# A change to a kernel

A Trainium2 kernel in raw Bass. Each change is traced through the code before it is run; then its result is given, and at the end why.

## The inputs

From the reference program:

~~~python
D_MODEL = 1024
BATCH = 1
SEQ = 512
DEPTH = 2
N_MIXERS = 2
EXPAND = 2
D_INNER = EXPAND * D_MODEL
CONV_WIDTH = 31
CONV_IN_PROJ = 3 * D_INNER
RET_HEADS = 4
RET_QK_DIM = D_MODEL // RET_HEADS
RET_V_DIM = D_INNER // RET_HEADS
RET_IN_PROJ = 2 * RET_HEADS * RET_QK_DIM + 2 * D_INNER
CHUNK = 128
ROPE_BASE = 10000.0
EPS = 1e-6
N_CONV_LAYERS = (DEPTH + 1) // 2
N_RET_LAYERS = DEPTH // 2
_first_inputs = first_inputs
_narrow_inputs = first_inputs
CTX_LEN = 256
GRID_W = 64
HEAD_DIM = 64
N_HEADS = 8
N_KV_HEADS = 2
GQA = N_HEADS // N_KV_HEADS
ATTN_WIDTH = N_HEADS * HEAD_DIM
KV_WIDTH = N_KV_HEADS * HEAD_DIM
WINDOW = 128
ATTN_BLOCK = 128
ATTN_SCALE = HEAD_DIM ** -0.5
CONV_WIDTH_2 = D_MODEL // 4
GM_WIDTH = D_MODEL // 4
GM_GROUPS = 4
GM_HEAD = GM_WIDTH // GM_GROUPS
MIX_WIDTH = ATTN_WIDTH + CONV_WIDTH_2 + GM_WIDTH
IN_WIDTH = ATTN_WIDTH + 2 * KV_WIDTH + 3 * CONV_WIDTH_2 + 2 * GM_WIDTH
N_GROUPS = 4
EXP_PER_GROUP = 8
TOP_K = 2
D_EXPERT = D_MODEL // 2
def setup_inputs(seed=0):
    out = dict(first_inputs(seed))
    for name, value in second_inputs(seed + 1).items():
        if name != "x":
            out[name + "_2"] = value
    return out
def setup_inputs(seed=0):
    import zlib
    import numpy as np
    out = dict(_drawn_inputs(seed))
    spreads = {}
    factors = {'attn_sink_2': 8.0, 'gm_bs_2': 8.0, 'b_rg_2': 5.139, 'b_re_2': 5.978}
    for name, (base, spread) in spreads.items():
        noise = np.random.default_rng([zlib.crc32(name.encode()), seed]).standard_normal(out[name].shape)
        drawn = base * np.exp(spread * noise) if base else spread * noise
        out[name] = __import__('jax').numpy.asarray(drawn.astype(out[name].dtype))
    for name, factor in factors.items():
        out[name] = (out[name] * factor).astype(out[name].dtype)
    return out
~~~

## The kernel

This version passes the check below. Parts that the changes do not touch are left out, as marked.

~~~python
from contextlib import ExitStack
import concourse.bass as bass
import numpy as np
from concourse import mybir
ALU = mybir.AluOpType
ACT = mybir.ActivationFunctionType
AX = mybir.AxisListType
F32 = mybir.dt.float32
I32 = mybir.dt.int32
P = 128
D = 1024
KD = D // P
S = 512
C = 256
TX, TC = S // P, C // P
T = TX + TC
DI = 2 * D
KI = DI // P
# ... lines 19 to 29 left out
CW = 512
CHUNK = KD * CW
BIG = 1e30
LAYERS = 2
RING = 0
FREE2 = 3 * CHUNK
XRES = 6 * CHUNK
TAB = XRES + T * D
TAB_N = 1088
# ... lines 39 to 45 stand in the diff
V_CW, V_LNG, V_LNB, V_CN, V_RN, V_C, V_SC, V_GB = 0, 512, 528, 544, 552, 560, 576, 588
V_N = 596
V_SINK, V_RB, V_ST = 596, 612, 700
# ... lines 49 to 74 left out
def build(nc, a, out, stop=None):
    ctx = ExitStack()
    with ctx:
        arena = ctx.enter_context(nc.sbuf_tensor("arena", [P, ARENA], F32))
        psum = ctx.enter_context(nc.psum_tensor("psum", [P, 8 * 512], F32))
        made = {}
        def sem(name):
            if name not in made:
                made[name] = ctx.enter_context(nc.semaphore(name))
            return made[name]
        def mem(at, n, parts=P):
            return arena[0:parts, at:at + n]
        def mem3(at, n, m, parts=P):
            return arena[0:parts, at:at + n * m].rearrange("p (n m) -> p n m", n=n)
        def bank(b, n=512, at=0):
            return psum[:, b * 512 + at:b * 512 + at + n]
        def bcast(ap, parts=P):
            return ap.partition_broadcast(parts)
        ident = mem(TAB + T_ID, P)
        tri = mem(TAB + T_TRI, P)
# ... lines 95 to 101 stand in the diff
        c_c = W0
        c_up = [mem(W0 + 8192 + 544 * k, 544) for k in range(2)]
        c_acc = [[mem(W0 + 9280 + 1024 * k + 512 * j, S) for j in range(2)] for k in range(2)]
        c_sg = [mem(W0 + 11328 + 512 * k, S) for k in range(2)]
        c_sum = mem(W0 + 12352, S)
        c_sq = mem(W0 + 12864, S)
        c_mean = mem(W0 + 13376, S)
        c_rstd = mem(W0 + 13888, S)
        c_tmp = [mem(W0 + 14400 + 512 * k, S) for k in range(2)]
# ... lines 111 to 119 stand in the diff
        r_g = W0 + 8192
        r_xn = mem3(W0, TX, D)
        r_decay = mem3(W0 + 16384, RH, S)
        r_cos, r_sin = mem(XRES + TX * D, S), mem(XRES + TX * D + S, S)
        r_t = [mem(XRES + TX * D + 1024 + 512 * k, S) for k in range(2)]
        r_pos = mem(FREE2 + CHUNK, S)
        r_posf, r_ang = mem(FREE2 + CHUNK + 512, S), mem(FREE2 + CHUNK + 1024, S)
        r_n = [mem(FREE2 + CHUNK + 1536 + 512 * k, S) for k in range(2)]
        r_s = [mem(FREE2 + o, S - P * j) for j, o in enumerate((0, 512, 896, 1152))]
        r_on = mem3(FREE2 + 1280, TX, RV)
        r_junk = mem(FREE2 + 3328, RV)
        f_g = mem(W0, D)
        b_hxT = mem3(FREE2, KD, T * P)
        b_hx = mem3(FREE2 + 6144, T, D)
        b_att = mem3(FREE2, AH // 2, T * P)
        b_gmT = mem3(FREE2 + 3072, 2, T * P)
        b_qT = mem3(FREE2 + 6144, AH // 2, T * P)
        b_kT = mem3(FREE2 + 9216, KVH, T * P)
        b_cv = mem3(FREE2 + 10752, 2, T * P)
        b_mod = [mem(W0 + D * j, D) for j in range(6)]
        b_ln = [mem(W0 + 6144 + D * j, D) for j in range(2)]
# ... lines 141 to 152 left out
        b_tmp = mem(W0 + 8192, D)
        o_wr = W0 + 9216
        b_wr = mem3(o_wr, KD, NG + E)
# ... lines 156 to 162 left out
        g_n = [mem(SMALL + V_ST + 264 + 8 * l, 8).bitcast(I32) for l in range(LAYERS)]
# ... lines 164 to 172 left out
        m_xs = [mem(W0 + 2048 + D * j, D) for j in range(2)]
        m_xsT = [mem3(W0 + 4096 + D * j, KD, P) for j in range(2)]
        m_sg, m_h = mem(W0 + 8192, DE), mem(W0 + 8704, DE)
        m_hT = mem3(W0 + 9216, KE, P)
        m_y = [mem(W0 + 13824 + D * j, D) for j in range(2)]
        m_gi = [mem(W0 + 16784 + 8 * j, 1).bitcast(I32) for j in range(2)]
        m_si = [mem(W0 + 16800 + 8 * j, 1).bitcast(I32) for j in range(2)]
        c_y = [mem3(FREE2 + 2048 * t if t < 3 else W0 + 10240 + 2048 * (t - 3), 2, D) for t in range(T)]
        def full(l):
            return list(range(T)) if l == 0 else list(range(TX))
        NBL = [2 * len(full(l)) * P // P + E for l in range(LAYERS)]
        moe_in = [nc.dram_tensor(f"moe_in{l}", (len(full(l)) * P, D), F32, kind="Internal").ap() for l in range(LAYERS)]
        slot_tok = [nc.dram_tensor(f"slot_tok{l}", ((NBL[l] + 2) * P, 2), I32, kind="Internal").ap()
                    for l in range(LAYERS)]
        moe_out = [nc.dram_tensor(f"moe_out{l}", (2 * len(full(l)) * P, D), F32, kind="Internal").ap()
                   for l in range(LAYERS)]
# ... lines 189 to 199 left out
        RANGE = [(0, S, 1), (S, C, S + 3)]
# ... lines 201 to 233 left out
        TOTAL |= {"rms_ss": 1, "rms_ms": 1, "rms_sd": 1, "rms_xn": TX, "rms_tp": KD, "rms_hT": KD,
                  "op_mm": 8, "op_chunk": 3, "op_x": 8, "hx_t": T, "hx_Ta": T, "hx_Td": T, "hx_in": T,
                  "mod_in": 16 * 12, "tok0": 32, "tok": 32 * T}
# ... lines 237 to 250 left out
        def chunk_cols(w, n):
            return w.rearrange("(k p) n -> p k n", p=P)[:, :, n * CW:(n + 1) * CW]
# ... lines 253 to 258 left out
        S_RIN = len(stream)
# ... lines 260 to 267 left out
        for l in range(LAYERS):
# ... lines 269 to 271 left out
                stream_done.append(("in_mm", past("in_mm", l) + sum(o[0] <= n for o in in_outputs(l))))
            for n in range(2):
                stream.append(chunk_rows(a["w_out"][l], n))
# ... lines 275 to 280 stand in the diff
            return slot(n).rearrange("p (k c) -> p k c", k=4)
        block = ctx.enter_context(nc.Block())
        @block.sync
        def _(sp):
# ... lines 285 to 322 stand in the diff
                sp.dma_start(slot(n).rearrange("p (k c) -> p k c", k=stream[n].shape[1]), stream[n])\
                    .then_inc(sem(f"st_w{n % 3}"), 16)
            for n in range(S_RIN):
                load(n)
            for n in range(S_RIN, S_ROUT):
                if n == S_RIN + 1:
                    sp.wait_ge(sem("op_mm"), past("op_mm", 0) + 8)
                    sp.wait_ge(sem("y_ready"), KI)
                    sp.dma_start(r_pos.bitcast(I32), bcast(a["positions"][0])).then_inc(sem("pos_in"), 16)
# ... lines 332 to 335 left out
            for l in range(LAYERS):
                sp.dma_start(mem(SMALL + V_SINK + AH * l, AH), bcast(a["attn_sink"][l])).then_inc(sem("rows_in"), 16)
                sp.dma_start(mem(SMALL + V_RB + (NG + E) * l, NG + E), bcast(a["b_router"][l]))\
                    .then_inc(sem("rows_in"), 16)
            sp.wait_ge(sem("ri_dve"), 16)
            for t in range(TC):
                sp.dma_start(xr[:, TX + t, :], a["ctx"][t * P:(t + 1) * P, :]).then_inc(sem("ctx_in"), 16)
            sp.wait_ge(sem("ra_o"), RH * TX)
            sp.dma_start(f_g, bcast(a["final_norm"])).then_inc(sem("fg_in"), 16)
            if stop == 1:
                sp.wait_ge(sem("fin_x"), TX)
                for t in range(TX):
                    sp.dma_start(out[t * P:(t + 1) * P, :], xr[:, t, :]).then_inc(sem("out"), 16)
# ... lines 349 to 360 stand in the diff
                nt = len(full(l))
                sp.wait_ge(sem("hx_in"), past("hx_in", 2 * l) + T)
                sp.dma_start(b_wsT, a["gm_wsT"][l]).then_inc(sem("ws"), 16)
                for j, k in enumerate(("ln1_g", "ln1_b")):
                    sp.dma_start(b_ln[j], bcast(a[k][l])).then_inc(sem("row_w"), 16)
                for n in range(base if l == 0 else base + 3, base + 6):
# ... lines 367 to 369 left out
                for who in ((0, 1) if l == 0 else (0,)):
                    for i_, j in enumerate((2, 4, 3)):
                        mod_row(l, who, j, 3 * who + i_)
# ... lines 373 to 375 left out
                for who in ((0, 1) if l == 0 else (0,)):
                    mod_row(l, who, 5, who)
                for j, k in enumerate(("ln2_g", "ln2_b")):
                    sp.dma_start(b_ln[j], bcast(a[k][l])).then_inc(sem("row_w"), 16)
# ... lines 380 to 386 left out
                kk = (KD, KD, KE)
                with sp.Fori(0, NBL[l] // 2) as i:
                    for p in range(2):
                        with sp.If(2 * i + p < count):
                            e = sp.value_load(g_be[0:1, bass.ds(2 * i + p, 1)], min_val=0, max_val=E - 1)
                            for j, used in enumerate(("m_w1", "m_w3", "m_w2")):
                                sp.wait_ge(sem(used), nb0 + 2 * i + (p + 1))
                                if (p, j) == (0, 2):
                                    sp.sem_inc(sem("settled"), 1)
                                    sp.wait_ge(sem("m_g0"), rows0[0] + (16 * l + 16))
                                    sp.sem_inc(sem("settled"), 1)
                                sp.dma_start(mem(RING + CHUNK * (3 * p + j), CHUNK)
                                             .rearrange("p (k c) -> p k c", k=kk[j]),
                                             ws[j][:, bass.ds(e * kk[j], kk[j]), :])\
# ... lines 401 to 405 left out
                if l + 1 < LAYERS:
                    sp.wait_ge(sem("mod_in"), past("mod_in", l) + 64 + 64 * (2 - l))
# ... lines 408 to 410 left out
            for t in range(TX):
                sp.wait_ge(sem("row_x"), past_rows(3) + t + 1)
                sp.dma_start(out[t * P:(t + 1) * P, :], xr[:, t, :]).then_inc(sem("out"), 16)
            sp.wait_ge(sem("out"), 16 * TX)
        @block.scalar
        def _(act):
            link = chain(act, "act_chain")
            act.sem_inc(sem("m_ya"), 1)
            def sum_squares(r, junk, ready):
                for t in range(TX):
                    ready(t)
                    link(act.activation(junk, xr[:, t, :], ACT.Square, accum_out=stats[:, t:t + 1]))
                act.activation(stats[:, 4:5], stats[:, 0:1], ACT.Copy).then_inc(sem("rms_ss"), 1)
# ... lines 424 to 426 left out
            def gain(r, hT, g):
                for k in range(KD):
                    act.wait_ge(sem("rms_tp"), past("rms_tp", r) + k + 1)
# ... lines 430 to 439 stand in the diff
                    act.wait_ge(sem("cv_b"), 2 * i + (p + 1))
                    act.wait_ge(sem("cv_dve_free"), 2 * i + (p + 1))
                    act.activation(c_sg[p], bank(2 + p), ACT.Sigmoid).then_inc(sem("cv_sg"), 1)
                    act.wait_ge(sem("cv_z"), 2 * i + (p + 1))
                    act.activation(arena[:, bass.ds(i * 1024 + (c_z + 512 * p), S)], bank(4 + p), ACT.Silu)\
# ... lines 445 to 447 left out
            act.sem_inc(sem("ln_sqadd"), 2)
            with act.Fori(0, KI // 2) as i:
                for p in range(2):
                    act.wait_ge(sem("ln_d"), 2 * i + (p + 1))
                    act.wait_ge(sem("ln_sqadd"), 2 * i + (p + 1))
                    act.activation(c_tmp[p], arena[:, bass.ds(i * 1024 + (c_c + 512 * p), S)], ACT.Square)\
# ... lines 454 to 456 left out
            with act.Fori(0, KI // 2) as i:
                for p in range(2):
                    act.wait_ge(sem("ln_n"), 2 * i + (p + 1))
                    act.wait_ge(sem("y_ready_tok"), 2 * i + (p + 1))
                    act.activation(c_tmp2[p], c_tmp[p], ACT.Silu,
                                   bias=small[:, bass.ds(i * 2 + (V_LNB + p), 1)],
                                   scale=small[:, bass.ds(i * 2 + (V_LNG + p), 1)]).then_inc(sem("ln_s"), 1)
            sum_squares(1, mem(FREE2, D), lambda t: act.wait_ge(sem("op_x"), past("op_x", 0) + 2 * (t + 1)))
# ... lines 465 to 469 left out
            for n in range(4, 12):
                for j in range(4):
                    act.wait_ge(sem("ri_mm"), 4 * n + j + 1)
                    b = bank(4 * (n % 2) + j)
                    if n < 8:
                        act.activation(r_v[:, j, (n - 4) * CW:(n - 3) * CW], b, ACT.Copy)\
                            .then_inc(sem("ri_act"), 1)
                    else:
                        act.activation(mem(r_g + S * (4 * (n - 8) + j), S), b, ACT.Silu)\
# ... lines 479 to 486 left out
            sum_squares(2, mem(W0 + D, D), lambda t: act.wait_ge(sem("op_x"), past("op_x", 1) + 2 * (t + 1)))
# ... lines 488 to 500 left out
            for l in range(LAYERS):
# ... lines 502 to 506 left out
                for n, (_, kind, w, who) in enumerate(outs):
                    if who != "act":
                        continue
                    act.wait_ge(sem("in_mm"), past("in_mm", l) + n + 1)
                    if kind == "g":
# ... lines 512 to 514 left out
                    t0, tn, place = RANGE[part]
# ... lines 516 to 528 left out
                def context_scores(u):
                    for hh in range(4):
# ... lines 531 to 533 left out
                        act.activation(b_sb[u % 2][:, hh, L:L + C], psum[:, 1024 * (hh % 2) + 512:1024 * (hh % 2) + 768],
# ... lines 535 to 570 left out
                for i_, t in enumerate(tiles):
# ... lines 572 to 586 left out
                with act.Fori(0, NBL[l] // 2) as i:
                    for p in range(2):
                        with act.If(2 * i + p < count):
                            act.wait_ge(sem("m_w1"), nb0 + 2 * i + (p + 3))
                            act.wait_ge(sem("m_h"), 1 + nb0 + 2 * i + p)
                            act.activation(m_sg, bank(2), ACT.Silu).then_inc(sem("m_sg"), 1)
# ... lines 593 to 597 left out
                            act.activation(m_y[p][:, 0:CW], bank(5), ACT.Copy).then_inc(sem("m_ya"), 1)
# ... lines 599 to 602 left out
                        act.activation(y0, y0, ACT.Copy, scale=g_gate[0][:, i_:i_ + 1]).then_inc(sem("y0_gated"), 1)
                    if i_ >= 1:
                        row_root(2 * l + 1, i_ - 1)
# ... lines 606 to 621 stand in the diff
                    if k >= 2:
                        pe.wait_ge(sem("rms_hT"), past("rms_hT", r) + k - 1)
                    for t in range(TX):
                        m = pe.transpose(bank(6 + k % 2, P, t * P), xn[:, t, k * P:(k + 1) * P], ident)
# ... lines 626 to 632 stand in the diff
                    for c in range(2):
# ... lines 634 to 645 stand in the diff
                pe.wait_ge(sem("ln_sq"), k + 1)
                pe.matmul(bank(7), c_ones, c_tmp[k % 2], start=(k == 0), stop=(k == KI - 1))\
                    .then_inc(sem("ln_sqadd"), 1)
            def out_product(r, base, y, ready):
                for k in range(KI):
# ... lines 651 to 657 stand in the diff
                                          slot_rows(n)[:, k % 4, hf * CW:(hf + 1) * CW],
                                          start=(k == 0), stop=(k == KI - 1))
                            if k == KI - 1:
# ... lines 661 to 663 left out
            pe.wait_ge(sem("cv_act_free"), KI + 2)
            pe.wait_ge(sem("ln_ve"), 1)
            out_product(0, 0, c_c, lambda k: pe.wait_ge(sem("y_ready"), k + 1))
# ... lines 667 to 673 stand in the diff
                elif n >= 6:
                    pe.wait_ge(sem("ri_act"), 4 * (n - 5))
                for j in range(4):
                    for k in range(KD):
# ... lines 678 to 680 left out
                        m = pe.matmul(bank(4 * (n % 2) + j), l_, r_, start=(k == 0), stop=(k == KD - 1))
# ... lines 682 to 723 left out
            def mod_transposes(q, i_):
# ... lines 725 to 729 left out
                for k in range(KD):
                    m = pe.transpose(bank(mod_bank(q, i_) + k // 4, P, (k % 4) * P), b_hx[:, t, k * P:(k + 1) * P], ident)
                m.then_inc(sem("hx_t"), 1)
            for l in range(LAYERS):
                tiles, outs, units = full(l), in_outputs(l), att_units(l)
                nt, base = len(tiles), S_B2[l]
                for i_ in range(T):
                    mod_transposes(2 * l, i_)
                pe.wait_ge(sem("hx_Ta"), past("hx_Ta", 2 * l) + T)
                pe.wait_ge(sem("hx_Td"), past("hx_Td", 2 * l) + T)
# ... lines 740 to 746 stand in the diff
                        pe.wait_ge(sem(f"in_{who8}"), past(f"in_{who8}", l) + taken(outs, n - 8, who8))
                    for k in range(KD):
                        if kind in ("q", "g"):
                            o, l_, r_ = bank(n % 8), b_hxT[:, k, w * P:(w + 1) * P], wc[:, k, :]
                        elif kind == "kv":
                            o, l_, r_ = bank(n % 8, 256), b_hxT[:, k, w * P:(w + 1) * P], wc[:, k, 0:256]
                        else:
                            f, part = w
                            t0, tn, _ = RANGE[part]
                            col = {"cb": 256, "cc": 0, "cx": 256}[kind] + f * P
                            o, l_, r_ = bank(n % 8, tn), wc[:, k, col:col + P], b_hxT[:, k, t0:t0 + tn]
                        m = pe.matmul(o, l_, r_, start=(k == 0), stop=(k == KD - 1))
# ... lines 759 to 774 left out
                for i_, t in enumerate(tiles):
# ... lines 776 to 791 left out
                def scores(u):
                    n, lo, hi, kv = units[u]
                    L = P * (hi - lo + 1)
                    for hh in range(4):
                        h, x = 4 * kv + hh, 4 * u + hh
                        part = slice(HD * (h % 2), HD * (h % 2) + HD)
# ... lines 798 to 803 left out
                        if L:
                            pe.matmul(psum[:, o - L:o], q, b_kT[part, kv, lo * P:(hi + 1) * P], start=True, stop=True)
                        pe.matmul(psum[:, o:o + C], q, b_kT[part, kv, S:S + C], start=True, stop=True)\
                            .then_inc(sem("at_s"), 1)
                def turn_and_weigh(u):
# ... lines 809 to 822 left out
                    for c, t in enumerate(keys):
# ... lines 824 to 830 left out
                        scores(u + 1)
                    turn_and_weigh(u)
# ... lines 833 to 839 stand in the diff
                    for hf in range(2):
                        for k in range(KD):
                            y = b_att[:, k] if k < 4 else b_cv[:, k - 4] if k < 6 else b_gmT[:, k - 6]
                            m = pe.matmul(bank(2 * (t % 4) + hf), y[:, t * P:(t + 1) * P],
                                          slot_rows(base + 4 + k // 4)[:, k % 4, hf * CW:(hf + 1) * CW],
                                          start=(k == 0), stop=(k == KD - 1))
                        m.then_inc(sem("ob_mm"), 1)
                if l == 0:
                    for j in ("m_w1", "m_w3", "m_w2"):
                        pe.sem_inc(sem(j), 2)
                    for j in ("m_ht", "m_t"):
                        pe.sem_inc(sem(j), 1)
                pe.wait_ge(sem("ob_x"), past("ob_x", l) + 2 * nt)
                pe.wait_ge(sem("wr"), past("wr", l) + 32)
                for i_ in range(nt + 1):
                    if i_ < nt:
                        mod_transposes(2 * l + 1, i_)
                    if i_ >= 1:
# ... lines 858 to 860 left out
                        for k in range(KD):
                            m = pe.matmul(bank(4, NG + E, (NG + E) * t), b_hxT[:, k, t * P:(t + 1) * P],
                                          b_wr[:, k, :], start=(k == 0), stop=(k == KD - 1))
# ... lines 864 to 887 left out
                with pe.Fori(0, NBL[l] // 2) as i:
                    for p in range(2):
                        with pe.If(2 * i + p < count):
                            pe.wait_ge(sem("m_ta"), nb0 + l + 2 * i + (p + 1))
                            pe.wait_ge(sem("m_td"), nb0 + l + 2 * i + (p + 1))
                            for j, (b, name) in enumerate(((2, "m_w1"), (3, "m_w3"))):
                                pe.wait_ge(sem(f"m_load{3 * p + j}"), rows0[p] + 16 * i + 16)
                                pe.wait_ge(sem("m_h"), 1 + nb0 + 2 * i + p)
                                w = mem3(RING + CHUNK * (3 * p + j), KD, DE)
                                for k in range(KD):
                                    m = pe.matmul(bank(b), m_xsT[p][:, k, :], w[:, k, :],
                                                  start=(k == 0), stop=(k == KD - 1))
# ... lines 900 to 911 left out
                            w = mem3(RING + CHUNK * (3 * p + 2), KE, D)
                            for hf in range(2):
                                for k in range(KE):
                                    m = pe.matmul(bank(5 + hf), m_hT[:, k, :], w[:, k, hf * CW:(hf + 1) * CW],
# ... lines 916 to 918 left out
        def _(dve):
            link = chain(dve, "dve_chain")
            for name in ("m_h", "m_yd"):
                dve.sem_inc(sem(name), 1)
            def rstd(r):
                dve.wait_ge(sem("rms_ss"), past("rms_ss", r) + 1)
                dve.tensor_scalar(stats[:, 0:4], stats[:, 0:4], 1.0 / D, EPS, ALU.mult, ALU.add)\
# ... lines 926 to 928 left out
            def normalise(r, xn):
                rstd(r)
# ... lines 931 to 969 stand in the diff
                        u, acc = c_up[p][:, j:j + S], c_acc[p][j % 2]
                        if j >= 2:
                            dve.wait_ge(tap, base + j)
# ... lines 973 to 976 left out
                        else:
                            ins = dve.scalar_tensor_tensor(out=acc, in0=u, scalar=w[:, j:j + 1], in1=acc,
# ... lines 979 to 987 stand in the diff
                dve.tensor_tensor(cf, cf, c_mean, ALU.subtract).then_inc(sem("ln_d"), 1)
            dve.wait_ge(sem("ln_sqadd"), KI + 2)
# ... lines 990 to 992 left out
            with dve.Fori(0, KI // 2) as i:
                for p in range(2):
                    dve.wait_ge(sem("ln_s_tok"), 2 * i + (p + 1))
                    dve.tensor_tensor(c_tmp[p], arena[:, bass.ds(i * 1024 + (c_c + 512 * p), S)], c_rstd,
                                      ALU.mult).then_inc(sem("ln_n"), 1)
            def residual(r):
                for t in range(TX):
                    for hf in range(2):
                        dve.wait_ge(sem("op_mm"), past("op_mm", r) + 2 * t + hf + 1)
                        xh = xr[:, t, hf * CW:(hf + 1) * CW]
# ... lines 1003 to 1022 left out
            dve.sem_inc(sem("rot_arg"), 1)
# ... lines 1024 to 1080 left out
            def finish_rows(q, tiles, first, mod_q, sc, free=None):
# ... lines 1082 to 1097 left out
                def mod_next(i_):
                    dve.wait_ge(sem("row_x"), past_rows(q) + i_ + 1)
                    if mod_q % 2 == 0:
                        dve.wait_ge(sem("mod_in"), past("mod_in", mod_q // 2) + 64)
# ... lines 1102 to 1133 left out
            dve.wait_ge(sem("mod_in"), 64)
# ... lines 1135 to 1141 left out
            for l in range(LAYERS):
# ... lines 1143 to 1159 left out
                for n, (_, kind, w, who) in enumerate(outs):
# ... lines 1161 to 1179 left out
                    else:
                        f, part = w
                        t0, tn, place = RANGE[part]
# ... lines 1183 to 1276 left out
                dve.wait_ge(sem("mod_in"), past("mod_in", l) + 64 + 48 * (2 - l))
                dve.wait_ge(sem("at_pv"), past("at_pv", l) + len(units))
                def add_product(i_, t):
                    for hf in range(2):
                        dve.wait_ge(sem("ob_mm"), past("ob_mm", l) + 2 * i_ + hf + 1)
                        cols = slice(hf * CW, (hf + 1) * CW)
# ... lines 1283 to 1349 left out
                dve.sem_inc(sem("dest"), 1)
# ... lines 1351 to 1363 left out
                for k_, oh in enumerate((oh1, oh2)):
# ... lines 1365 to 1385 left out
                dve.sem_inc(sem("meta"), 1)
# ... lines 1387 to 1396 left out
                with dve.Fori(0, NBL[l] // 2) as i:
                    for p in range(2):
                        with dve.If(2 * i + p < count):
# ... lines 1400 to 1411 left out
                            dve.tensor_copy(m_y[p][:, CW:D], bank(6)).then_inc(sem("m_yd"), 1)
                dve.wait_ge(sem("mod_in"), past("mod_in", l) + 64 + 64 * (2 - l))
                def combine(i_, t):
# ... lines 1415 to 1419 left out
                    link(dve.tensor_tensor(y0, y0, b_mod[int(t >= TX)], ALU.mult))
                    link(dve.scalar_tensor_tensor(out=xr[:, t, :], in0=xr[:, t, :], scalar=ALPHA, in1=y0,
                                                  op0=ALU.mult, op1=ALU.add))
                if l + 1 < LAYERS:
                    finish_rows(2 * l + 1, tiles, combine, 2 * l + 2, (3, 5))
                else:
                    finish_rows(2 * l + 1, tiles, combine, None, None)
# ... lines 1427 to 1448 stand in the diff
            with pool.Fori(0, KI // 2) as i:
                for p in range(2):
                    pool.wait_ge(sem("ln_s"), 2 * i + (p + 1))
                    pool.sem_inc(sem("ln_s_tok"), 1)
                    pool.tensor_tensor(arena[:, bass.ds(i * 1024 + (c_c + 512 * p), S)], c_tmp2[p],
                                       arena[:, bass.ds(i * 1024 + (c_z + 512 * p), S)], ALU.mult)\
                        .then_inc(sem("y_ready"), 1)
                    pool.wait_ge(sem("y_ready"), 2 * i + (p + 1))
                    pool.sem_inc(sem("y_ready_tok"), 1)
            if stop == 1:
                return
            def add_bias(q, i_, t):
                pool.wait_ge(sem("row_n"), past_rows(q) + i_ + 1)
                pool.tensor_tensor(xr[:, t, :], xr[:, t, :], b_ln[1], ALU.add).then_inc(sem("row_x"), 1)
            def add_shift(q, i_, sh):
                t = mod_order(q)[i_]
                pool.wait_ge(sem("hx_scaled"), past("hx_in", q) + i_ + 1)
                pool.tensor_tensor(b_hx[:, t, :], b_hx[:, t, :], b_mod[sh[t >= TX]], ALU.add)\
                    .then_inc(sem("hx_in"), 1)
            def finish_rows(q, tiles, mod_q, sh):
                pool.wait_ge(sem("row_w"), 32 * (q + 1))
                for i_, t in enumerate(tiles):
# ... lines 1471 to 1477 left out
            for l in range(LAYERS):
# ... lines 1479 to 1490 left out
                for i_ in range(nt):
                    for k in range(2):
                        pool.indirect_dma_start(out=slot_tok[l], in_=g_ids[:, 2 * i_ + k, :],
                                                out_offset=bass.IndirectOffsetOnAxis(g_dest[k][:, i_:i_ + 1], 0),
# ... lines 1495 to 1500 left out
                def settled():
                    pool.sem_inc(sem("settled"), 1)
                def gather(p, block):
                    pool.tensor_copy(m_gi[p], g_idx[:, 0, block]).then_inc(sem("m_ib"), 1)
                def fetch(p):
                    settled()
                    pool.indirect_dma_start(out=m_xs[p], in_=moe_in[l], out_offset=None,
                                            in_offset=bass.IndirectOffsetOnAxis(m_gi[p], 0))\
# ... lines 1509 to 1512 left out
                for p in range(2):
                    gather(p, slice(p, p + 1))
                    pool.wait_ge(sem("m_ib"), 2 * nb0 + (2 * l + p + 1))
                    fetch(p)
                with pool.Fori(0, NBL[l] // 2) as i:
                    for p in range(2):
                        with pool.If(2 * i + p < count):
# ... lines 1520 to 1525 left out
                            pool.sem_inc(sem("m_free"), 1)
                            pool.tensor_copy(m_si[p], g_idx[:, 1, bass.ds(2 * i + p, 1)]).then_inc(sem("m_ib"), 1)
# ... lines 1528 to 1535 left out
                rows = [pool.value_load(g_n[l][0:1, 1 + p:2 + p], min_val=16, max_val=16 * NBL[l]) for p in range(2)]
                for p in range(2):
                    pool.wait_ge(sem(f"m_out{p}"), rows0[p] + rows[p])
                    pool.wait_ge(sem(f"m_g{p}"), rows0[p] + rows[p] + (16 * l + 16))
                settled()
                pool.sem_inc(sem("m_done"), 1)
                finish_rows(2 * l + 1, tiles, 2 * l + 2 if l + 1 < LAYERS else None, (2, 4))
def vectors(conv_dw_w, conv_dw_b, conv_ln_g, conv_ln_b, conv_norm, ret_norm, c_2, c_ctx_2, conv_w_2, gm_bs_2):
    def cols(v):
# ... lines 1545 to 1580 left out
~~~

## The check

Each version is built for the chip and then run in the instruction-level simulator with its race detector on. The run must end, and the outputs must be finite and agree with the reference within bounds. A version can fail by a data race, a semaphore race, a deadlock, NaN or inf, wrong values, a read of memory that it has not written, or a refusal by the build. The simulator fills memory that was never written with NaN and refuses most reads of bytes that still belong to an earlier tile. The race detector takes semaphore waits and drains, with what follows from them, as order. Queue order serves between TensorE's matmuls and transposes, except in the row-tile case below; on another engine it does not order a compute instruction's write after an earlier compute instruction's read, whatever the distance. It also counts as data races, when nothing orders them, two engines on one PSUM bank and 32-partition quadrant, reads included; two matmuls from different row tiles of one tiling mode into one bank and quadrant; and two Pool instructions in which different Q7 cores both read or both write the same 16 partitions, the cores being counted from each operand's start partition. A wait on an engine's compute instruction covers its earlier compute instructions. Most reads of SBUF or PSUM bytes last written under another tensor's name are refused, padding included.

## Change 1, to the kernel above

~~~diff
--- before.py
+++ after.py
@@ -39,7 +39,7 @@
 SMALL = TAB + TAB_N
 SMALL_N = 1024
 W0 = SMALL + SMALL_N
-W0_N = 18432
+W0_N = 20352
 ARENA = W0 + W0_N
 T_ID, T_TRI, T_BAND, T_ROPE, T_FREQ = 0, 128, 256, 640, 896
 T_EI, T_BI, T_TOK = 897, 929, 977
@@ -95,7 +95,7 @@
         xr = mem3(XRES, T, D)
         small = mem(SMALL, SMALL_N)
         stats = mem(SMALL + V_ST, SMALL_N - V_ST)
-        mod = nc.dram_tensor("mod_rows", (LAYERS, 2, 6 * D), F32, kind="Internal").ap()
+        mod = nc.dram_tensor("mod_rows", (2, LAYERS * 6 * D), F32, kind="Internal").ap()
         c_hT = mem3(FREE2, KD, S)
         c_z = FREE2 + CHUNK
         c_xn = mem3(FREE2 + CHUNK, TX, D)
@@ -111,9 +111,15 @@
         c_tmp2 = [mem(W0 + 15424 + 512 * k, S) for k in range(2)]
         c_ones = mem(W0 + 16448, P)
         c_wb = [mem(W0 + 16576 + 32 * k, 32) for k in range(2)]
-        a_bias = [mem(W0 + 6 * D * l, 6 * D, 2) for l in range(LAYERS)]
-        a_row = [mem(FREE2 + 2 * CHUNK + 1024 * k, CW, 2) for k in range(3)]
-        a_c = mem(SMALL + V_C, 16)
+        a_half = [mem3(o, 4, CW) for o in (XRES + TX * D, W0 + 16640)]
+        a_c = mem3(SMALL + V_C, KD, 2)
+        a_cT = mem3(W0 + 18688, KD, 32)
+        a_sum = [mem(W0 + 18944 + 384 * k, 384) for k in range(2)]
+        def ada_rows(g, who):
+            rows = arena[who:97 + who:32, W0 + 18944 + 384 * (g % 2):W0 + 18944 + 384 * (g % 2) + 384]
+            return rows.rearrange("j (c n) -> j c n", c=3)
+        def ada_cols(v, g):
+            return v[3 * CW * g:3 * CW * (g + 1)].rearrange("(c j n) -> j c n", c=3, j=4)
         r_q = FREE2 + CHUNK
         r_k = FREE2 + 2 * CHUNK
         r_v = mem3(W0, TX, DI)
@@ -275,6 +281,8 @@
                 stream_done.append(("ob_mm", past("ob_mm", l) + 2 * len(full(l))))
         def slot(n):
             return mem(RING + CHUNK * (n % 3), CHUNK)
+        def streamed(n):
+            return 16 * (n // 3 + 1 + (24, 24, 0)[n % 3])
         def slot_cols(n):
             return slot(n).rearrange("p (k c) -> p k c", k=KD)
         def slot_rows(n):
@@ -285,38 +293,34 @@
             sp.dma_start(mem(TAB, TAB_N), a["tab"]).then_inc(sem("const_in"), 16)
             sp.dma_start(mem(SMALL, V_N), a["vec"]).then_inc(sem("const_in"), 16)
             wa = [a["w_ada"][l].rearrange("(k p) n -> p k n", p=P) for l in range(LAYERS)]
-            def ada(l, s, cols):
-                sp.dma_start(slot_cols(s), wa[l][:, :, cols]).then_inc(sem(f"st_w{s}"), 16)
-            for s in range(3):
-                ada(0, s, slice(s * CW, (s + 1) * CW))
-                if s == 0:
-                    for l in range(LAYERS):
-                        sp.dma_start(a_bias[l], bcast(a["b_ada"][l], 2)).then_inc(sem("x_in"), 16)
-                    for t in range(TX):
-                        sp.dma_start(xr[:, t, :], a["x"][t * P:(t + 1) * P, :]).then_inc(sem("x_in"), 16)
-            with sp.Fori(1, 4) as i:
-                for s in range(3):
-                    sp.wait_ge(sem("ada_mm"), 3 * i + (s - 2))
-                    ada(0, s, bass.ds(i * (3 * CW) + s * CW, CW))
-            with sp.Fori(0, 4) as i:
-                for s in range(3):
-                    sp.wait_ge(sem("ada_mm"), 3 * i + (s + 10))
-                    ada(1, s, bass.ds(i * (3 * CW) + s * CW, CW))
+            def ada(n):
+                if n >= 2:
+                    sp.wait_ge(sem("ada_mm"), n - 1)
+                l, c = divmod(n // 2, 12)
+                sp.dma_start(a_half[n % 2], wa[l][:, 4 * (n % 2):4 * (n % 2) + 4, c * CW:(c + 1) * CW])\
+                    .then_inc(sem(f"st_w{n % 2}"), 16)
+            for t in range(TX):
+                sp.dma_start(xr[:, t, :], a["x"][t * P:(t + 1) * P, :]).then_inc(sem("x_in"), 16)
             wc = a["conv_w_in"].rearrange("(k p) n -> p k n", p=P)
             def group(s, col):
                 for role in range(3):
                     sp.dma_start(mem3(RING + 6144 * s + 2048 * role, KD, 256),
                                  wc[:, :, bass.ds(role * DI + col, 256)]).then_inc(sem(f"cv_w{s}"), 16)
-            sp.wait_ge(sem("ada_mm"), 24)
             group(0, 0)
+            ada(0)
+            ada(1)
             group(1, 256)
-            with sp.Fori(1, 4) as i:
-                for s in range(2):
-                    sp.wait_ge(sem("cv_z"), 4 * i + (2 * s - 2))
-                    group(s, i * 512 + s * 256)
+            for g in range(8):
+                for m in range(6):
+                    if g or m >= 2:
+                        ada(6 * g + m)
+                if g + 2 < 8:
+                    sp.wait_ge(sem("cv_z"), 2 * g + 2)
+                    group(g % 2, (g + 2) * 256)
             def load(n):
                 if n == 0:
                     sp.wait_ge(sem("cv_z"), KI)
+                    sp.wait_ge(sem("ada_mm"), 48)
                 elif n >= 3:
                     name, count = stream_done[n - 3]
                     sp.wait_ge(sem(name), count)
@@ -349,12 +353,13 @@
                 sp.wait_ge(sem("out"), 16 * TX)
                 return
             def mod_row(l, who, j, place):
-                sp.dma_start(b_mod[place], bcast(mod[l][who][j * D:(j + 1) * D])).then_inc(sem("mod_in"), 16)
+                at = (6 * l + j) * D
+                sp.dma_start(b_mod[place], bcast(mod[who][at:at + D])).then_inc(sem("mod_in"), 16)
             def first_rows(l):
                 for who, j, place in ((1, 0, 4), (1, 1, 5), (0, 0, 2), (0, 1, 3)):
                     mod_row(l, who, j, place)
-            for s in range(3):
-                sp.wait_ge(sem(f"ada_out{s}"), 16 * 8)
+            for s in range(2):
+                sp.wait_ge(sem(f"ada_out{s}"), 32 * 4)
             first_rows(0)
             for l in range(LAYERS):
                 base = S_B2[l]
@@ -430,10 +435,11 @@
                     act.activation(hT[:, k, :], bank(6 + k % 2), ACT.Copy, scale=small[:, g + k:g + k + 1])\
                         .then_inc(sem("rms_hT"), 1)
             act.wait_ge(sem("const_in"), 32)
-            act.activation(mem(SMALL + V_ST + 40, 16), a_c, ACT.Silu).then_inc(sem("c_act"), 1)
-            sum_squares(0, mem(FREE2, D), lambda t: act.wait_ge(sem("x_in"), 16 * (LAYERS + TX)) if t == 0 else None)
+            sum_squares(0, mem(FREE2, D), lambda t: act.wait_ge(sem("x_in"), 16 * TX) if t == 0 else None)
             root(0)
             gain(0, c_hT, V_CN)
+            act.wait_ge(sem("zeroed"), 1)
+            act.activation(a_cT[:, :, 0:2], a_c, ACT.Silu).then_inc(sem("c_act"), 1)
             act.sem_inc(sem("cv_act_free"), 2)
             with act.Fori(0, KI // 2) as i:
                 for p in range(2):
@@ -606,16 +612,6 @@
         @block.tensor
         def _(pe):
             pe.wait_ge(sem("const_in"), 32)
-            pe.wait_ge(sem("c_act"), 1)
-            cT = mem3(SMALL + V_ST + 40, KD, 2)
-            with pe.Fori(0, 8) as i:
-                for s in range(3):
-                    pe.wait_ge(sem(f"st_w{s}"), 16 * i + 16)
-                    pe.wait_ge(sem("ada_free"), 3 * i + (s + 1))
-                    for k in range(KD):
-                        m = pe.matmul(bank(s)[0:2], cT[:, k, :], slot_cols(s)[:, k, :],
-                                      start=(k == 0), stop=(k == KD - 1))
-                    m.then_inc(sem("ada_mm"), 1)
             def transposes(r, xn):
                 pe.wait_ge(sem("rms_xn"), past("rms_xn", r) + TX)
                 for k in range(KD):
@@ -626,7 +622,18 @@
                     m.then_inc(sem("rms_tp"), 1)
             transposes(0, c_xn)
             pe.wait_ge(sem("rms_hT"), past("rms_hT", 0) + KD)
-            pe.wait_ge(sem("ada_free"), 27)
+            pe.wait_ge(sem("c_act"), 1)
+            def ada_half(i, s, m):
+                c, kh = m // 2, m % 2
+                if m == 0:
+                    pe.wait_ge(sem("ada_free"), 2 * i + (s + 1))
+                pe.wait_ge(sem(f"st_w{kh}"), 96 * i + 16 * (3 * s + c + 1))
+                for k in range(4):
+                    for j in range(4):
+                        m_ = pe.matmul(psum[32 * j:32 * j + 32, 512 * (6 + s) + P * c:512 * (6 + s) + P * c + P],
+                                       a_cT[:, 4 * kh + k, :], a_half[kh][:, k, P * j:P * j + P],
+                                       start=(kh == 0 and k == 0), stop=(kh == 1 and k == 3))
+                m_.then_inc(sem("ada_mm"), 1)
             with pe.Fori(0, 4) as i:
                 for s in range(2):
                     pe.wait_ge(sem(f"cv_w{s}"), 48 * i + 48)
@@ -634,12 +641,13 @@
                         f1 = 4 * i + (2 * s + c + 1)
                         pe.wait_ge(sem("cv_act_free"), f1)
                         pe.wait_ge(sem("cv_dve_free"), f1)
-                        for role, b, name in ((1, 2, "cv_b"), (0, 0, "cv_a"), (2, 4, "cv_z")):
+                        for n, (role, b, name) in enumerate(((1, 2, "cv_b"), (0, 0, "cv_a"), (2, 4, "cv_z"))):
                             w = mem3(RING + 6144 * s + 2048 * role, KD, 256)
                             for k in range(KD):
                                 m = pe.matmul(bank(b + c), w[:, k, c * P:(c + 1) * P], c_hT[:, k, :],
                                               start=(k == 0), stop=(k == KD - 1))
                             m.then_inc(sem(name), 1)
+                            ada_half(i, s, 3 * c + n)
             pe.wait_ge(sem("ln_sum"), 1)
             pe.matmul(bank(6), c_ones, c_sum, start=True, stop=True).then_inc(sem("ln_mm"), 1)
             for k in range(KI):
@@ -651,7 +659,7 @@
                     ready(k)
                     if k % 4 == 0:
                         n = base + k // 4
-                        pe.wait_ge(sem(f"st_w{n % 3}"), 16 * (n // 3 + 9))
+                        pe.wait_ge(sem(f"st_w{n % 3}"), streamed(n))
                     for t in range(TX):
                         for hf in range(2):
                             m = pe.matmul(bank(2 * t + hf), mem(y + S * k + P * t, P),
@@ -667,7 +675,7 @@
             transposes(1, r_xn)
             pe.wait_ge(sem("rms_hT"), past("rms_hT", 1) + KD)
             for n in range(12):
-                pe.wait_ge(sem(f"st_w{(S_RIN + n) % 3}"), 16 * ((S_RIN + n) // 3 + 9))
+                pe.wait_ge(sem(f"st_w{(S_RIN + n) % 3}"), streamed(S_RIN + n))
                 w = slot_cols(S_RIN + n)
                 if 2 <= n < 6:
                     pe.wait_ge(sem("ri_dve"), 4 * (n - 1))
@@ -740,7 +748,7 @@
                 for n, (c, kind, w, who) in enumerate(outs):
                     if n == 0 or outs[n - 1][0] != c:
                         g = base + c
-                        pe.wait_ge(sem(f"st_w{g % 3}"), 16 * (g // 3 + 9))
+                        pe.wait_ge(sem(f"st_w{g % 3}"), streamed(g))
                         wc = slot_cols(g)
                     if n >= 8:
                         who8 = outs[n - 8][3]
@@ -833,7 +841,7 @@
                 pe.wait_ge(sem("at_o"), past("at_o", l) + 2 * len(units))
                 pe.wait_ge(sem("cv_y"), past("cv_y", l) + 2 * (2 - l))
                 for n in range(base + 4, base + 6):
-                    pe.wait_ge(sem(f"st_w{n % 3}"), 16 * (n // 3 + 9))
+                    pe.wait_ge(sem(f"st_w{n % 3}"), streamed(n))
                 for t in tiles:
                     if t >= 4:
                         pe.wait_ge(sem("ob_x"), past("ob_x", l) + 2 * (t - 3))
@@ -931,39 +939,28 @@
                 for t in range(TX):
                     dve.tensor_scalar(xn[:, t, :], xr[:, t, :], stats[:, 12 + t:13 + t], None, ALU.mult)\
                         .then_inc(sem("rms_xn"), 1)
+            dve.memset(a_cT, 0.0).then_inc(sem("zeroed"), 1)
+            for p in range(2):
+                dve.memset(a_sum[p], 0.0).then_inc(sem("zeroed"), 1)
             normalise(0, c_xn)
-            dve.sem_inc(sem("ada_free"), 3)
-            dve.wait_ge(sem("x_in"), 16 * (LAYERS + TX))
-            def ada_row(l, i, s, first=False):
-                dve.wait_ge(sem("ada_mm"), 3 * i + (12 * l + s + 1))
-                if not first:
-                    dve.wait_ge(sem(f"ada_out{s}"), 16 * i + 64 * l)
-                dve.tensor_tensor(a_row[s], bank(s)[0:2],
-                                  arena[0:2, bass.ds(i * (3 * CW) + (W0 + 6 * D * l + s * CW), CW)],
-                                  ALU.add).then_inc(sem("ada_free"), 1)
-            for s in range(3):
-                ada_row(0, 0, s, first=True)
-            for l in range(LAYERS):
-                with dve.Fori(1 - l, 4) as i:
-                    for s in range(3):
-                        ada_row(l, i, s)
+            dve.sem_inc(sem("ada_free"), 2)
             for p in range(2):
                 link(dve.memset(c_up[p][:, 0:TAPS - 1], 0.0))
             dve.sem_inc(sem("cv_dve_free"), 2)
             vw = small[:, V_CW:V_CW + 512]
             PER = TAPS + 2
-            dve.wait_ge(sem("ada_saved"), 1)
-            with dve.Fori(0, KI // 2) as i:
-                for p in range(2):
-                    base = (2 * PER) * i + p * PER
+            with dve.Fori(0, 4) as i:
+                for s, p in ((0, 0), (0, 1), (1, 0), (1, 1)):
+                    q = 2 * s + p
+                    base = (4 * PER) * i + q * PER
                     tap = sem("cv_tap")
-                    dve.wait_ge(sem("cv_a"), 2 * i + (p + 1))
-                    dve.wait_ge(sem("cv_sg"), 2 * i + (p + 1))
+                    dve.wait_ge(sem("cv_a"), 4 * i + (q + 1))
+                    dve.wait_ge(sem("cv_sg"), 4 * i + (q + 1))
                     dve.tensor_tensor(c_up[p][:, TAPS - 1:TAPS - 1 + S], bank(p), c_sg[p], ALU.mult)\
                         .then_inc(sem("cv_dve_free"), 1)
-                    dve.tensor_copy(c_wb[p], arena[:, bass.ds(i * 64 + (SMALL + V_CW + 32 * p), 32)])\
+                    dve.tensor_copy(c_wb[p], arena[:, bass.ds(i * 128 + (SMALL + V_CW + 32 * q), 32)])\
                         .then_inc(tap, 1)
-                    dve.wait_ge(sem("cv_dve_free"), 2 * i + (p + 3))
+                    dve.wait_ge(sem("cv_dve_free"), 4 * i + (q + 3))
                     dve.wait_ge(tap, base + 1)
                     w = c_wb[p]
                     for j in range(TAPS):
@@ -979,9 +976,14 @@
                                                            op0=ALU.mult, op1=ALU.add)
                         ins.then_inc(tap, 1)
                     dve.wait_ge(tap, base + (TAPS + 1))
-                    dve.tensor_tensor(arena[:, bass.ds(i * 1024 + (c_c + 512 * p), S)], c_acc[p][0], c_acc[p][1],
+                    dve.tensor_tensor(arena[:, bass.ds(i * 2048 + (c_c + 512 * q), S)], c_acc[p][0], c_acc[p][1],
                                       ALU.add).then_inc(sem("cv_c"), 1)
                     dve.sem_inc(tap, 1)
+                    if p == 1:
+                        dve.wait_ge(sem("ada_mm"), 12 * i + (6 * s + 6))
+                        dve.wait_ge(sem(f"ada_b{s}"), 32 * i + 32)
+                        dve.tensor_tensor(a_sum[s], bank(6 + s, 384), a_sum[s], ALU.add)\
+                            .then_inc(sem("ada_free"), 1)
             dve.wait_ge(sem("ln_act"), 1)
             with dve.Fori(0, KI) as i:
                 cf = arena[:, bass.ds(i * S + c_c, S)]
@@ -1427,22 +1429,26 @@
         @block.gpsimd
         def _(pool):
             link = chain(pool, "pool_chain")
-            for l in range(LAYERS):
-                with pool.Fori(0, 4) as i:
-                    for s in range(3):
-                        pool.wait_ge(sem("ada_free"), 3 * i + (12 * l + s + 4))
-                        pool.dma_start(mod[l][:, bass.ds(i * (3 * CW) + s * CW, CW)], a_row[s])\
-                            .then_inc(sem(f"ada_out{s}"), 16)
-            for s in range(3):
-                pool.wait_ge(sem(f"ada_out{s}"), 16 * 8)
+            def ada_bias(g):
+                for who in range(2):
+                    pool.dma_start(ada_rows(g, who), ada_cols(a["b_ada"].rearrange("l n -> (l n)"), g))\
+                        .then_inc(sem(f"ada_b{g % 2}"), 16)
             link(pool.memset(c_ones, 1.0 / DI))
             link(pool.memset(c_sum, 0.0))
-            pool.sem_inc(sem("ada_saved"), 1)
-            with pool.Fori(0, KI) as i:
-                pool.wait_ge(sem("cv_c"), i + 1)
-                pool.tensor_tensor(c_sum, c_sum, arena[:, bass.ds(i * S + c_c, S)], ALU.add)\
-                    .then_inc(sem("cv_sum"), 1)
-                pool.wait_ge(sem("cv_sum"), i + 1)
+            pool.wait_ge(sem("zeroed"), 3)
+            for g in range(2):
+                ada_bias(g)
+            for g in range(8):
+                for i in (2 * g, 2 * g + 1):
+                    pool.wait_ge(sem("cv_c"), i + 1)
+                    pool.tensor_tensor(c_sum, c_sum, mem(c_c + S * i, S), ALU.add).then_inc(sem("cv_sum"), 1)
+                    pool.wait_ge(sem("cv_sum"), i + 1)
+                pool.wait_ge(sem("ada_free"), g + 3)
+                for who in range(2):
+                    pool.dma_start(ada_cols(mod[who], g), ada_rows(g, who)).then_inc(sem(f"ada_out{g % 2}"), 16)
+                if g + 2 < 8:
+                    pool.wait_ge(sem(f"ada_out{g % 2}"), 32 * (g // 2 + 1))
+                    ada_bias(g + 2)
             pool.sem_inc(sem("ln_sum"), 1)
             pool.sem_inc(sem("y_ready_tok"), 2)
             pool.sem_inc(sem("ln_s_tok"), 2)
~~~

### Trace

1. Diff, in order.
 - `W0_N` goes from 18432 to 20352, so `ARENA` grows.
 - `mod_rows` becomes (2, 12288), indexed by who first.
 - `a_bias` and `a_row` go. `a_half`, a 32-wide `a_cT`, `a_sum`, `ada_rows` and `ada_cols` come.
 - `streamed(n)` replaces the `+ 9` counts on `st_w*` in five places.
 - SP: the `w_ada` loads become 48 halves interleaved with the conv groups; `load(0)` also waits on `ada_mm`; `mod_row` is reindexed; the `ada_out` waits change.
 - ACT: the Silu moves after `gain` and waits on `zeroed`.
 - PE: the up-front ada loop goes; `ada_half` writes banks 6 and 7 inside the conv loop.
 - DVE: memsets, a four-chunk conv body, and an add from bank 6+s into `a_sum`.
 - Pool: bias DMAs, output DMAs, unrolled conv sums.

2. Space. XRES = 24576, TAB = 30720, SMALL = 31808, W0 = 32832, ARENA = 53184 floats = 212736 bytes per partition. Trn2's 224 KiB less 16 KiB of scratch, as the Trainium skill's SBUF page states, is about 208 KiB, of which about 212,800 bytes are usable. It fits by about 100 bytes, and no other SBUF tensor is printed.

3. Layout. Within W0: `c_tmp2` ends at 16448, `c_ones` at 16576, `c_wb` at 16640, `a_half[1]` at 18688, `a_cT` at 18944, `a_sum` at 19712. All are disjoint. `a_half[0]` covers 28672..30720, the context rows of `xr`, and ends exactly at TAB. Does anything else write those rows early? Context loads wait on `ri_dve`. The rotary tables `r_cos` and `r_sin` and the scratch `r_t` belong to the retention phase. DVE's last group waits for `ada_mm` 12*3+6+6 = 48, and SP waits for 48 before `load(0)`, so both are ordered behind the last read of the halves. `r_decay` overlaps `a_half[1]` and `c_ones`; its writer is left out, but it already had to follow the layer-norm use of `c_ones`, which comes after `ln_sum`.

4. Half loads. `ada(n)` waits `ada_mm >= n-1`, so half n-2, the last user of the same buffer and the same `st_w`, is finished. n=2 waits for 1, n=25 for 24, n=47 for 46. PE half number is 6g+m with g = 2i+s, and its chunk is 6i+3s+c. It waits for `96*i + 16*(3*s+c+1)`: first 16, at g=3, c=1 it is 96+80 = 176 = 16*11, last 288+96 = 384 = 16*24. One DMA per semaphore is in flight, so no partial completion can meet another's wait.

5. Can SP and PE block each other? SP issues group 0, halves 0 and 1, group 1, then halves 2..5. It then waits `cv_z >= 2`. PE signals its second `cv_z` before half 5, which is already issued. Group 2 is loaded into slot 0 next, then halves 6..11. For general g, halves 6g..6g+5 need only progress within group g, whose weights came two rounds earlier. At g=5 the wait is 12 and group 7 is loaded at column 1792. The final rounds issue only halves. No cycle.

6. `ada_free`. DVE gives 2, then 1 per group. PE waits for g+1 at m=0, meaning group g-2 has been read from bank 6+s: g=0 passes on the initial 2, g=2 needs 3, g=7 needs 8. DVE's add for g waits `ada_mm >= 6g+6`. PE reaches that without DVE's add for g: its c=1 waits need only two earlier conv chunks back. Bias g+2 is issued by Pool after output g, and DVE needs it only at group g+2. No cycle here either.

7. PSUM. Each matmul has K=128, M=32, N=128 and writes partitions 32j..32j+31, columns 128c..128c+127 of bank 6+s. Does a start flag damage an open sum? The Trainium skill's PSUM page has it clear bits over the bank times the written quadrants. For each j, the c group opens at m=2c and closes at m=2c+1 before c+1 opens; the four j groups lie in different quadrants. Clearing bits keeps finished data. Conv matmuls between the halves use banks 0..5. All operands have the same full row range, so there is no row-tile conflict, and start partitions 0, 32, 64 and 96 are those the TensorE page permits. The stationary operand is 32 wide, matching the output.

8. Bank conflicts. While DVE reads bank 6+s, PE can write bank 7-s only; writing 6+s waits on `ada_free`. The first use follows `rms_hT` KD, so ACT has read the transposes. After the loop, `bank(6)` and `bank(7)` for the layer norm follow `ln_sum`, which Pool raises after `ada_free >= 10`, thus after the last DVE read.

9. Unwritten bytes. DVE clears all of `a_cT`; ACT waits `zeroed >= 1`, met by that first memset since DVE increments in order, and writes columns 0 and 1. PE waits `c_act`. The other 30 rows of each quadrant become zero sums. DVE reads 384 columns on 128 partitions, all written. `a_sum` is wholly cleared, Pool waits `zeroed >= 3`, and bias DMAs then fill rows who+32j. The slice `who:97+who:32` gives 0,32,64,96 or 1,33,65,97.

10. Column mapping. `ada_cols` places c*512 + j*128 + n at [j,c,n] from base 1536g, the same as chunk 3g+c and slice P*j on PE. The flat bias is (l n), chunk 12 starts layer 1 at 6144, and `mod_row` reads (6l+j)*D. These agree, including group 4, the first of layer 1.

11. Bias and output reuse. Each group posts 32 on `ada_b{s}`; DVE waits 32i+32, the full count of both DMAs. Pool waits `ada_free >= g+3`, issues two output DMAs, then waits `ada_out` at 32*(g//2+1) before overwriting the same rows with the bias of g+2. At g=5 that is 96. Groups 6 and 7 finish at 128, which SP awaits before reading `mod`.

12. Is a partition step of 32 legal in those DMAs? The one-row rule on dim 0 is stated for compute engines. For DMA, the DMA page says the partition comes from dim 0, with later steps inside the row: dim 0 steps partitions and c, n stay in the row. The rule is respected. The Trainium skill does not expressly state a stride of 32 in dim 0, which leaves a small build risk.

13. DVE conv body. Chunk = 4i+q. `base` is 33*chunk: copy 1, taps 31, `sem_inc` 1. Chunk 0 starts at 0, chunk 6 (i=1, q=2) at 132+66 = 198, chunk 15 at 396+99 = 495. The `cv_dve_free` wait is chunk+3, counting the initial 2 and this increment, and it also covers earlier reads of `c_acc[p]`. `i*2048 + 512*q` and `i*128 + 32*q` match the old addresses. The added DVE op touches no conv buffer.

14. Pool sums: i runs 0..15 over `c_c + S*i`; each waits `cv_c` and its own `cv_sum`. The memsets stay linked. The SBUF-page rule keeping GpSimd off PSUM is kept, since DVE does the PSUM read.

15. Stream counts. `st_w0` and `st_w1` hold 24 earlier completions and `st_w2` none. n=0 waits 16*25, n=1 16*25, n=2 16, n=3 16*26. `load(0)` waits `ada_mm >= 48`, so its increments cannot meet a pending half wait. `cv_z >= 16` frees the ring.

16. Removed waits. `x_in` now totals 64, awaited by ACT before `rms_ss`, and DVE follows `rms_ss`. `ada_saved` guarded `c_ones` and `c_sum` overlaying bias storage, which no longer exists. PE's wait for 27 guarded banks 0..2, no longer used by ada.

17. Weighing. No printed line gives a fault. The riskiest new access is the DVE read of bank 6+s with its in-place `a_sum` update amid PE and Pool traffic. It is closed by `ada_mm` 6g+6, `ada_b{s}` 32i+32 and PE's `ada_free` g+1. What remains is builder acceptance of the strided partition DMA and the margin of about 100 bytes. The forecast is a pass.

Verdict before the run: it passes the check (chance of passing: 83 in 100).

### Result

The version passed the check. It also gave the right result on a Trainium2 chip.

## Why change 1 passed

A near version failed with a semaphore race:

~~~text
SemaphoreRace: SP (I-184) increments semaphore 104:st_w1 from 384 to 400 and is not ordered after PE (I-2080)'s wait for it >= 384, which can be met by SP (I-181) (incremented it to 384) and also by this update: on hardware the wait may pass after either.
~~~

From that version to this one:

~~~diff
--- before.py
+++ after.py
@@ -321,4 +321,5 @@
                 if n == 0:
                     sp.wait_ge(sem("cv_z"), KI)
+                    sp.wait_ge(sem("ada_mm"), 48)
                 elif n >= 3:
                     name, count = stream_done[n - 3]
~~~

The easiest place to break is the handover of `st_w1` from the ada halves to the weight stream. PE's last half waits for `96*i + 16*(3*s+c+1)` = 288 + 96 = 384, and SP's `ada(47)` is the DMA that brings the count to 384. `load(1)` then raises the same semaphore to 400.

`load(0)` already waits for `cv_z` at KI = 16, but that is too early. PE runs `m.then_inc(sem(name), 1)` for `cv_z` and only then calls `ada_half(i, s, 3 * c + n)` with m = 5. The wait for 384 can therefore still be pending when `cv_z` reaches 16.

The line `sp.wait_ge(sem("ada_mm"), 48)` closes this, because the 48th `ada_mm` increment comes from the matmul behind that wait. The near version lacks only this line. Its message names SP's increment from 384 to 400 as not ordered after PE's wait for 384. `st_w0` was not exposed: its last half wait, at m = 4, comes before the sixteenth `cv_z` in PE's order.

The deciding rule comes from the message: an increment that could also meet a pending wait must be ordered after that wait, or after the increments that the wait counts.

The trace in hindsight. The forecast was right. Step 15 decided it: `load(0)` waits for `ada_mm >= 48`, so the stream's increments cannot meet a pending half wait. It did not work out that `cv_z` alone falls short, and step 17 ranked another access as riskiest.

Step 1 is false in "in five places": `streamed` replaces the old count in four waits. Step 16 is false in "guarded `c_ones` and `c_sum` overlaying bias storage": `a_bias` ended at W0 + 12288, while `c_sum` began at W0 + 12352 and `c_ones` at W0 + 16448. On step 14, the rule that keeps GpSimd off PSUM stands on the PSUM page. Step 5 is inexact in "need only progress within group g": halves 6g and 6g+1 wait for `ada_mm` at 6g-1 and 6g, which the last two halves of group g-1 bring; those halves are already issued, so there is still no cycle.

The result settles two doubts, the margin of about 100 bytes and the DMAs with a partition step of 32: both built and ran, and the chip gave the right result. Step 3 left `r_decay` resting on left-out lines.

To carry over. When a semaphore passes from one set of DMAs to another, check that the first new increment is ordered after the consumer's last old wait, or after the increments that this wait counts. A signal that the consumer gives before that wait, as `cv_z` is here, does not order it.
